# A change to a kernel

A Trainium2 kernel in Tile. Each change is traced through the code before it is run; then its result is given, and at the end why.

## The inputs

From the reference program:

~~~python
D_MODEL = 2048
BATCH = 1
SEQ = 256
DEPTH = 1
N_HEADS = 16
QK_NOPE_DIM = 128
QK_ROPE_DIM = 64
QK_HEAD_DIM = QK_NOPE_DIM + QK_ROPE_DIM
V_HEAD_DIM = 128
Q_LORA_RANK = 512
KV_LORA_RANK = 512
MLA_WIDTH = N_HEADS * V_HEAD_DIM
ROPE_THETA = 10000.0
Q_BLOCK = 128
POOL_WINDOWS = (2, 4, 8, 16)
POOL_GROUPS = len(POOL_WINDOWS)
POOL_GROUP_DIM = 256
POOL_WIDTH = POOL_GROUPS * POOL_GROUP_DIM
N_BRANCHES = 2
RMS_EPS = 1e-6
LN_EPS = 1e-5
DEEPNORM_ALPHA = (2.0 * DEPTH) ** 0.25
DEEPNORM_BETA = (8.0 * DEPTH) ** -0.25
IN_SPLITS = (Q_LORA_RANK, KV_LORA_RANK + QK_ROPE_DIM, MLA_WIDTH, POOL_WIDTH, POOL_WIDTH, N_BRANCHES * D_MODEL)
IN_WIDTH = sum(IN_SPLITS)
IN_OFFSETS = tuple(sum(IN_SPLITS[:i + 1]) for i in range(len(IN_SPLITS) - 1))
kernel_name = 'hybrid_mla_pool_gated_deepnorm_adaln'
_drawn_inputs = setup_inputs
def setup_inputs(seed: int = 0) -> dict:
    key = jax.random.key(seed)
    ks = jax.random.split(key, 18)
    L, D = DEPTH, D_MODEL
    def nrm(k, shape, scale):
        return jax.random.normal(k, shape, jnp.float32) * scale
    return {
        'x': nrm(ks[0], (BATCH, SEQ, D), 1.0),
        'c': nrm(ks[1], (BATCH, D), 1.0),
        'positions': jnp.broadcast_to(jnp.arange(SEQ, dtype=jnp.int32), (BATCH, SEQ)),
        'w_ada': nrm(ks[2], (L, D, 3 * D), 0.1 * D ** -0.5),
        'b_ada': nrm(ks[3], (L, 3 * D), 0.01),
        'w_in': nrm(ks[4], (L, D, IN_WIDTH), D ** -0.5),
        'b_gates': nrm(ks[5], (L, N_BRANCHES * D), 0.01),
        'q_norm_g': 1.0 + nrm(ks[6], (L, Q_LORA_RANK), 0.01),
        'w_q_b': nrm(ks[7], (L, Q_LORA_RANK, N_HEADS * QK_HEAD_DIM), Q_LORA_RANK ** -0.5),
        'kv_norm_g': 1.0 + nrm(ks[8], (L, KV_LORA_RANK), 0.01),
        'w_kv_b': nrm(ks[9], (L, KV_LORA_RANK, N_HEADS * (QK_NOPE_DIM + V_HEAD_DIM)), KV_LORA_RANK ** -0.5),
        'w_mla_o': nrm(ks[10], (L, MLA_WIDTH, D), DEEPNORM_BETA * MLA_WIDTH ** -0.5),
        'w_pool_g': nrm(ks[11], (L, POOL_GROUPS, POOL_GROUP_DIM, POOL_GROUP_DIM), POOL_GROUP_DIM ** -0.5),
        'pool_scale': 1.0 + nrm(ks[12], (L, POOL_WIDTH), 0.02),
        'w_pool_o': nrm(ks[13], (L, POOL_WIDTH, D), DEEPNORM_BETA * POOL_WIDTH ** -0.5),
        'w_out': nrm(ks[14], (L, D, D), DEEPNORM_BETA * D ** -0.5),
        'ln_g': 1.0 + nrm(ks[15], (L, D), 0.01),
        'ln_b': nrm(ks[16], (L, D), 0.01),
    }
def setup_inputs(seed=0):
    import zlib
    import numpy as np
    out = dict(_drawn_inputs(seed))
    spreads = {}
    factors = {'c': 4.658,
     'w_ada': 4.42,
     'b_ada': 8.0,
     'b_gates': 21.408,
     'q_norm_g': 30.789,
     'w_q_b': 3.822,
     'kv_norm_g': 35.675,
     'pool_scale': 82.17,
     'ln_g': 158.225,
     'ln_b': 171.247}
    for name, (base, spread) in spreads.items():
        noise = np.random.default_rng([zlib.crc32(name.encode()), seed]).standard_normal(out[name].shape)
        drawn = base * np.exp(spread * noise) if base else spread * noise
        out[name] = __import__('jax').numpy.asarray(drawn.astype(out[name].dtype))
    for name, factor in factors.items():
        out[name] = (out[name] * factor).astype(out[name].dtype)
    return out
~~~

## The kernel

This version passes the check below.

~~~python
import math
from contextlib import ExitStack
import concourse.bass as bass
import concourse.tile as tile
from concourse import mybir
from concourse.masks import make_identity
from concourse._compat import with_exitstack
F32 = mybir.dt.float32
F32R = mybir.dt.float32r
I32 = mybir.dt.int32
AF = mybir.ActivationFunctionType
ALU = mybir.AluOpType
P = 128
D = 2048
S = 256
KT = D // P
H = 16
DN = 128
DR = 64
DQ = DN + DR
DV = 128
RANK = 512
RK = RANK // P
POOL_WINDOWS = (2, 4, 8, 16)
PAD = 16
RMS_EPS = 1e-6
LN_EPS = 1e-5
ALPHA = 2.0 ** 0.25
UNIT = 2048
HALF = UNIT // 2
RAWB = 5
HB = 4
NCHUNK = 27
NW = 8
SPL = 0
WA = (0.0, 0.0, 0.0)
WB = (0.85, 0.9, 0.85)
N0, N1, P0, P1, M0, M1 = 0.13, 0.5, 0.35, 0.8, 0.84, 0.92
NEG = -3.0e38
OFF_QKV = 0
OFF_KPE = 1024
OFF_MG = 1088
OFF_PI = 3136
OFF_PG = 4160
OFF_G = 5184
KGROUPS = ((0, 2), (2, 4), (6, 6), (12, 4))
@with_exitstack
def hybrid_layer(
    ctx: ExitStack,
    tc: tile.TileContext,
    x, c, positions, w_ada, b_ada, w_in, b_gates, q_norm_g, w_q_b, kv_norm_g, w_kv_b,
    w_mla_o, w_pool_g, pool_scale, w_pool_o, w_out, ln_g, ln_b, rope_const,
    out,
):
    nc = tc.nc
    V, A, T, G = nc.vector, nc.scalar, nc.tensor, nc.gpsimd
    x, out = x[0], out[0]
    w_ada, w_in = w_ada[0], w_in[0]
    w_q_b, w_kv_b, w_mla_o = w_q_b[0], w_kv_b[0], w_mla_o[0]
    w_pool_g, w_pool_o, w_out = w_pool_g[0], w_pool_o[0], w_out[0]
    const = ctx.enter_context(tc.tile_pool(name="const", bufs=1))
    stage = ctx.enter_context(tc.tile_pool(name="stage", bufs=2))
    chunk = ctx.enter_context(tc.tile_pool(name="chunk", bufs=NCHUNK))
    work = ctx.enter_context(tc.tile_pool(name="work", bufs=2))
    psum = ctx.enter_context(tc.tile_pool(name="psum", bufs=8, space=bass.MemoryType.PSUM))
    def bank():
        return psum.tile([P, 512], F32, tag="ps", name="ps")
    def wk(n, name, dt=F32):
        return work.tile([P, 512], dt, tag="W", name=name, bufs=NW)[:, :n]
    def ck(dt=F32, shape=(P, 4, S), name="ck"):
        return chunk.tile(list(shape), dt, tag="C", name=name)
    def split(src, hi, lo):
        A.activation(hi, src, AF.Copy)
        V.tensor_tensor(lo, src, hi.bitcast(F32), op=ALU.subtract)
    def mm3(ps, wh, wl, xh, xl, first, last):
        T.matmul(ps, lhsT=wh, rhs=xh, start=first, stop=False, skip_group_check=True)
        T.matmul(ps, lhsT=wh, rhs=xl, start=False, stop=False, skip_group_check=True)
        T.matmul(ps, lhsT=wl, rhs=xh, start=False, stop=last, skip_group_check=True)
    class Raw:
        def __init__(self, pieces, parts):
            self.pieces, self.left, self.tile = pieces, parts, None
        def fetch(self):
            self.tile = stage.tile([P, UNIT], F32, tag="raw", name="raw", bufs=RAWB)
            for dst, src in self.pieces(self.tile):
                nc.sync.dma_start(dst, src)
    class Job:
        def __init__(self, fn, raw=None, view=None, pool=None):
            self.fn, self.raw, self.view, self.pool, self.pair = fn, raw, view, pool, None
        def convert(self):
            src = self.view(self.raw.tile)
            n = math.prod(src.shape[1:])
            if self.pool == "C":
                hi, lo = [ck(F32R, shape=(P, HALF), name=n) for n in ("wh", "wl")]
            else:
                hi, lo = [stage.tile([P, HALF], F32R, tag=n, name=n, bufs=HB) for n in ("hi", "lo")]
            if len(src.shape) == 4:
                hi, lo = [w[:, :n].rearrange("p (a r b) -> p a r b", a=src.shape[1], r=src.shape[2]) for w in (hi, lo)]
                split(src, hi, lo)
                self.pair = [w.rearrange("p a r b -> p a (r b)") for w in (hi, lo)]
            else:
                hi, lo = [w[:, :n].rearrange("p (a b) -> p a b", a=src.shape[1]) for w in (hi, lo)]
                split(src, hi, lo)
                self.pair = (hi, lo)
    def execute(jobs):
        events = []
        nxt, held = 0, 0
        for i, jb in enumerate(jobs):
            while nxt < len(jobs):
                j = jobs[nxt]
                if j.view is None:
                    if j.raw is not None:
                        events.append((1, nxt))
                    nxt += 1
                    continue
                if j.pool is None:
                    if held >= HB:
                        break
                    held += 1
                events.append((0, nxt))
                nxt += 1
            if jb.raw is None or jb.view is not None:
                events.append((1, i))
            if jb.view is not None and jb.pool is None:
                held -= 1
        order, seen = [], set()
        for kind, i in events:
            r = jobs[i].raw
            if r is not None and id(r) not in seen:
                seen.add(id(r))
                order.append(r)
        f, live = 0, 0
        for kind, i in events:
            jb = jobs[i]
            while f < len(order) and live < RAWB:
                order[f].fetch()
                f += 1
                live += 1
            if kind == 0:
                jb.convert()
            else:
                jb.fn(*(jb.pair or ((jb.raw.tile,) if jb.raw is not None and jb.view is None else ())))
                jb.pair = None
            if jb.raw is not None and (kind == 0 or jb.view is None):
                jb.raw.left -= 1
                if jb.raw.left == 0:
                    live -= 1
    def weave(main, *others):
        res = []
        n = len(main)
        marks = []
        for lst, a, b in others:
            for q, jb in enumerate(lst):
                marks.append((n * (a + (b - a) * (q + 1) / len(lst)), len(marks), jb))
        marks.sort(key=lambda m: m[:2])
        q = 0
        for i, jb in enumerate(main):
            res.append(jb)
            while q < len(marks) and marks[q][0] <= i + 1:
                res.append(marks[q][2])
                q += 1
        return res + [m[2] for m in marks[q:]]
    def todo(*fns):
        return [Job(f) for f in fns]
    def kview(src):
        return src.rearrange("(k p) n -> p k n", p=P)
    def block(src, nk, cols, fns, axis):
        n = nk * cols
        raw = Raw(lambda t: [(t[:, :n].rearrange("p (k n) -> p k n", k=nk), src)], len(fns))
        jobs = []
        for i, fn in enumerate(fns):
            def view(t, i=i):
                v = t[:, :n].rearrange("p (k n) -> p k n", k=nk)
                if axis == "c":
                    w = cols // len(fns)
                    return v[:, :, i * w:(i + 1) * w]
                w = nk // len(fns)
                return v[:, i * w:(i + 1) * w, :]
            jobs.append(Job(fn, raw, view))
        return jobs
    c_sb = const.tile([P, KT], F32, name="c_sb")
    nc.sync.dma_start(c_sb, c[0].rearrange("(p t) -> p t", t=KT))
    xt = []
    for t in range(2):
        for j in range(2):
            xx = stage.tile([P, HALF], F32, tag="lo", name="x0", bufs=HB)
            nc.sync.dma_start(xx, x[t * P:(t + 1) * P, j * HALF:(j + 1) * HALF])
            xt.append(xx)
    s_c = const.tile([P, KT], F32, name="s_c")
    A.activation(s_c, c_sb, AF.Silu)
    ident = const.tile([P, P], F32, name="ident")
    make_identity(nc, ident)
    ones = const.tile([P, P], F32, name="ones")
    V.memset(ones, 1.0)
    vecs = const.tile([P, P], F32, name="vecs")
    V.memset(vecs, 0.0)
    vT = const.tile([P, 80], F32, name="vT")
    VB_ADA, VB_G, VB_PS, VB_Q, VB_KV = 0, 32, 64, 72, 76
    def load_vecs():
        for o, n, src in (
            (VB_ADA, 32, b_ada[0, 0:2 * D]), (VB_G, 32, b_gates[0]), (VB_PS, 8, pool_scale[0]),
            (VB_Q, 4, q_norm_g[0]), (VB_KV, 4, kv_norm_g[0]),
        ):
            nc.sync.dma_start(vecs[o:o + n, :], src.rearrange("(r q) -> r q", q=P))
    mask = const.tile([P, 3, P], F32, name="mask")
    rcount = const.tile([P, 4, PAD], F32, name="rcount")
    def late_consts():
        G.memset(mask, 0.0)
        for j in (0, 2):
            G.affine_select(
                out=mask[:, j, :], in_=mask[:, j, :], pattern=[[-1, P]], compare_op=ALU.is_ge,
                fill=NEG, base=0, channel_multiplier=1,
            )
        for g, w in enumerate(POOL_WINDOWS):
            G.memset(rcount[:, g, :], 1.0 / w)
            for t in range(min(w - 1, PAD)):
                G.memset(rcount[:, g, t:t + 1], 1.0 / (t + 1))
    w_ada_v = w_ada.rearrange("(p t) e -> p t e", t=KT)
    mod_shift = const.tile([P, KT], F32, name="mod_shift")
    mod_scale = const.tile([P, KT], F32, name="mod_scale")
    nT, hh, hl = [], [], []
    def accumulate(accs, raw, per, ui):
        w = accs[0].shape[1]
        for i in range(per):
            t = ui * per + i
            src = raw[:, i * w:(i + 1) * w]
            acc = accs[t % 2]
            if t < 2:
                V.tensor_scalar(acc, src, s_c[:, t:t + 1], None, op0=ALU.mult)
            else:
                V.scalar_tensor_tensor(acc, src, s_c[:, t:t + 1], acc, op0=ALU.mult, op1=ALU.add)
    def ada_jobs(k0, nk):
        ncol = nk * P
        per = UNIT // (2 * ncol)
        nu = KT // per
        accs = []
        def unit(raw, ui):
            if ui == 0:
                for _ in range(2):
                    accs.append(ck(shape=(P, 1024), name="acc")[:, :2 * ncol] if nk > 2 else wk(2 * ncol, "acc"))
            accumulate(accs, raw, per, ui)
        def pieces(t, ui):
            rv = t[:, :per * 2 * ncol].rearrange("p (t s n) -> p t s n", t=per, s=2)
            return [
                (rv[:, :, i, :], w_ada_v[:, ui * per:(ui + 1) * per, i * D + k0 * P:i * D + (k0 + nk) * P])
                for i in range(2)
            ]
        def finish():
            V.tensor_tensor(accs[0], accs[0], accs[1], op=ALU.add)
            pa = bank()
            for j in range(2 * nk):
                T.matmul(pa[:, j:j + 1], lhsT=accs[0][:, j * P:(j + 1) * P], rhs=ones[:, 0:1], start=True, stop=True)
            V.tensor_tensor(
                mod_shift[:, k0:k0 + nk], pa[:, 0:nk], vT[:, VB_ADA + k0:VB_ADA + k0 + nk], op=ALU.add,
            )
            V.scalar_tensor_tensor(
                mod_scale[:, k0:k0 + nk], pa[:, nk:2 * nk], 1.0,
                vT[:, VB_ADA + KT + k0:VB_ADA + KT + k0 + nk], op0=ALU.add, op1=ALU.add,
            )
            for k in range(k0, k0 + nk):
                h = nT[k // 4][:, k % 4, :]
                A.activation(h, h, AF.Identity, scale=mod_scale[:, k:k + 1], bias=mod_shift[:, k:k + 1])
            k = k0
            while k < k0 + nk:
                e = min(k0 + nk, (k // 4 + 1) * 4)
                if k // 4 == len(hh):
                    hh.append(ck(F32R, name="hh"))
                    hl.append(ck(F32R, name="hl"))
                sl = slice(k % 4, k % 4 + e - k)
                split(nT[k // 4][:, sl, :], hh[k // 4][:, sl, :], hl[k // 4][:, sl, :])
                k = e
        return [
            Job(lambda r, ui=ui: unit(r, ui), Raw(lambda t, ui=ui: pieces(t, ui), 1)) for ui in range(nu)
        ] + todo(finish)
    def rstd_steps(dst, var, eps, ve, t):
        def a():
            V.tensor_scalar(ve, var, eps, None, op0=ALU.add)
            A.activation(t, ve, AF.Sqrt)
            V.reciprocal(dst, t)
        def b():
            V.tensor_tensor(t, dst, dst, op=ALU.mult)
            V.tensor_tensor(t, t, ve, op=ALU.mult)
            V.tensor_scalar(t, t, -0.5, 1.5, op0=ALU.mult, op1=ALU.add)
            V.tensor_tensor(dst, dst, t, op=ALU.mult)
        return a, b
    def ln_stats(stats):
        mv = work.tile([P, 8], F32, tag="mv", name="mv")
        V.bn_aggr(mv[:, 0:2], stats.rearrange("p a b -> p (a b)"))
        for f in rstd_steps(mv[:, 2:3], mv[:, 1:2], LN_EPS, mv[:, 3:4], mv[:, 4:5]):
            f()
        return mv[:, 0:1], mv[:, 2:3]
    def input_norm():
        load_vecs()
        for t in range(2):
            st = work.tile([P, 4, 6], F32, tag="bns", name="bns")
            for j in range(4):
                V.bn_stats(st[:, j, :], xt[2 * t + j // 2][:, (j % 2) * 512:(j % 2 + 1) * 512])
            mu, rs = ln_stats(st)
            nmr = work.tile([P, 1], F32, tag="nmr", name="nmr")
            V.tensor_scalar(nmr, mu, rs, -1.0, op0=ALU.mult, op1=ALU.mult)
            for j in range(2):
                xx = xt[2 * t + j]
                A.activation(xx, xx, AF.Identity, scale=rs, bias=nmr)
        pv = bank()
        T.transpose(pv[:, :P], vecs, ident)
        A.copy(vT, pv[:, :80])
        for q in range(4):
            nT.append(ck(name="nT"))
            for t in range(2):
                pt = bank()
                for j in range(4):
                    k = q * 4 + j
                    T.transpose(
                        pt[:, j * P:(j + 1) * P], xt[2 * t + k // 8][:, (k % 8) * P:(k % 8 + 1) * P], ident,
                    )
                A.copy(nT[q][:, :, t * P:(t + 1) * P], pt.rearrange("p (j n) -> p j n", j=4))
    def hsl(tiles, k):
        return tiles[k // 4][:, k % 4, :]
    reg = {n: [] for n in ("qkv", "pi", "pg", "gp", "mg", "gm")}
    OFFS = {"qkv": OFF_QKV, "pi": OFF_PI, "pg": OFF_PG, "gp": OFF_G + D, "mg": OFF_MG, "gm": OFF_G}
    w_in_v = kview(w_in)
    def dest(name, f, n):
        while len(reg[name]) <= f // 4:
            reg[name].append(ck(name=name))
        return reg[name][f // 4][:, f % 4:f % 4 + n, :]
    def post(name, f, src):
        dst = dest(name, f, src.shape[1])
        if name in ("mg", "pg"):
            A.activation(dst, src, AF.Silu)
        else:
            b = VB_G + (16 if name == "gp" else 0) + f
            for i in range(src.shape[1]):
                A.activation(dst[:, i, :], src[:, i, :], AF.Sigmoid, bias=vT[:, b + i:b + i + 1])
    def win_jobs(name, k0, nk, first, last):
        half = HALF // (nk * P)
        nft = 8 if name in ("qkv", "pi", "pg") else 16
        open_ps = {}
        def fn(wh, wl, f0):
            for fi in range(half):
                f = f0 + fi
                if f % 2 == 0:
                    open_ps[0] = bank()
                ps = open_ps[0]
                o = (f % 2) * S
                for k in range(nk):
                    mm3(
                        ps[:, o:o + S], wh[:, k, fi * P:(fi + 1) * P], wl[:, k, fi * P:(fi + 1) * P],
                        hsl(hh, k0 + k), hsl(hl, k0 + k), k == 0, k == nk - 1,
                    )
                if f % 2 == 1:
                    dst = dest(name, f - 1, 2)
                    pv = ps.rearrange("p (a n) -> p a n", a=2)
                    if first:
                        A.copy(dst, pv)
                    else:
                        V.tensor_tensor(dst, pv, dst, op=ALU.add)
                    if last and name not in ("qkv", "pi"):
                        post(name, f - 1, dst)
        jobs = []
        step = UNIT // (nk * P) // half * half
        for f0 in range(0, nft, step):
            col = OFFS[name] + f0 * P
            n = min(step, nft - f0)
            jobs += block(
                w_in_v[:, k0:k0 + nk, col:col + n * P], nk, n * P,
                [lambda a, b, f=f0 + i: fn(a, b, f) for i in range(0, n, half)], "c",
            )
        return jobs
    def proj_T(wv, nkt, col, xh, xl, done):
        banks = {}
        def fn(wh, wl, kc, b):
            if kc == 0:
                banks[b] = bank()
            for i in range(2):
                for k in range(4):
                    mm3(
                        banks[b][:, i * S:(i + 1) * S], wh[:, k, i * P:(i + 1) * P], wl[:, k, i * P:(i + 1) * P],
                        xh[kc][:, k, :], xl[kc][:, k, :], kc == 0 and k == 0 and i == 0,
                        kc == nkt // 4 - 1 and k == 3,
                    )
            if kc == nkt // 4 - 1:
                done(b, banks[b].rearrange("p (a n) -> p a n", a=2))
        jobs = []
        for kc in range(nkt // 4):
            jobs += block(
                wv[:, kc * 4:(kc + 1) * 4, col:col + 512], 4, 512,
                [lambda a, b, q=q, kc=kc: fn(a, b, kc, q) for q in range(2)], "c",
            )
        return jobs
    kpe = [const.tile([P, S], F32, name=f"kpe{i}") for i in range(2)]
    cos_t = const.tile([P, S], F32, name="cos_t")
    sin_t = const.tile([P, S], F32, name="sin_t")
    rc = const.tile([P, 2], F32, name="rc")
    rt = {}
    def rope_load():
        nc.sync.dma_start(rc, rope_const)
        rt["pos"] = wk(S, "pos", I32)
        nc.sync.dma_start(rt["pos"], positions[0:1, :].broadcast_to([P, S]))
    def parts3(v):
        res = []
        for _ in range(2):
            m, e = math.frexp(v)
            q = math.ldexp(math.floor(m * 2 ** 11), e - 11)
            res.append(q)
            v -= q
        res.append(v)
        return res
    def rope_tables():
        rtile = ck(name="rt")
        ang, kk, wrap = [rtile[:, i, :] for i in range(3)]
        V.tensor_copy(ang, rt["pos"])
        V.tensor_scalar(ang, ang, rc[:, 0:1], None, op0=ALU.mult)
        two_pi = 2.0 * math.pi
        magic = 1.5 * 2.0 ** 23
        for period in (two_pi * 4096.0, two_pi):
            V.tensor_scalar(kk, ang, 1.0 / period, magic, op0=ALU.mult, op1=ALU.add)
            V.tensor_scalar(kk, kk, magic, None, op0=ALU.subtract)
            for part in parts3(period):
                V.scalar_tensor_tensor(ang, kk, -part, ang, op0=ALU.mult, op1=ALU.add)
        V.tensor_scalar(kk, ang, math.pi / 2.0, None, op0=ALU.add)
        V.tensor_scalar(wrap, kk, math.pi, two_pi, op0=ALU.is_gt, op1=ALU.mult)
        V.tensor_tensor(kk, kk, wrap, op=ALU.subtract)
        for dst, src in ((sin_t, ang), (cos_t, kk)):
            V.tensor_scalar(src, src, 3.1415925, -3.1415925, op0=ALU.min, op1=ALU.max)
            A.activation(dst, src, AF.Sin)
        V.tensor_scalar(sin_t, sin_t, rc[:, 1:2], None, op0=ALU.mult)
    def rope(dst, ps, n):
        sw = wk(S, "sw")
        for b in range(n // 64):
            for o in (0, 32):
                A.copy(sw[b * 64 + o:b * 64 + o + 32, :], ps[b * 64 + 32 - o:b * 64 + 64 - o, :])
        V.tensor_tensor(sw[:n], sw[:n], sin_t[:n], op=ALU.mult)
        V.tensor_tensor(dst, ps[:n], cos_t[:n], op=ALU.mult)
        V.tensor_tensor(dst, dst, sw[:n], op=ALU.add)
    def kpe_jobs():
        st = {}
        def fn(wh, wl, q):
            if q == 0:
                st[0] = bank()
            pk = st[0][:, :S]
            for k in range(KT // 2):
                kk = q * (KT // 2) + k
                mm3(pk, wh[:, k, :], wl[:, k, :], hsl(hh, kk), hsl(hl, kk), kk == 0, kk == KT - 1)
            if q == 1:
                both = wk(S, "kpe2")
                rope(both, pk, P)
                for i in range(2):
                    r, o = slice(64 * i, 64 * i + 64), slice(64 - 64 * i, 128 - 64 * i)
                    A.copy(kpe[i][r, :], both[r, :])
                    V.memset(kpe[i][o, :], 0.0)
        n = KT * DR
        raw = Raw(lambda t: [
            (t[:, :n].rearrange("p (k n) -> p k n", k=KT), w_in_v[:, :, OFF_KPE:OFF_KPE + DR])
        ], 2)
        def view(t, q):
            v = t[:, q * n // 2:(q + 1) * n // 2].rearrange("p (k r n) -> p k r n", r=1, n=DR)
            return v.broadcast_to([P, KT // 2, 2, DR])
        return [Job(lambda a, b, q=q: fn(a, b, q), raw, lambda t, q=q: view(t, q)) for q in range(2)]
    cn_h, cn_l = [], []
    nm = {}
    def norm_jobs():
        def sq(i):
            if i == 0:
                nm["ps"] = bank()
            t = ck(name="sq")
            A.activation(t, reg["qkv"][i], AF.Square)
            for f in range(RK):
                T.matmul(
                    nm["ps"][:, i * S:(i + 1) * S], lhsT=ones, rhs=t[:, f, :], start=f == 0, stop=f == RK - 1,
                )
        def mean():
            nm["r"] = [wk(512, "mr") for _ in range(4)]
            V.tensor_scalar(nm["r"][0], nm["ps"], 1.0 / RANK, None, op0=ALU.mult)
        def rs(i):
            r = nm["r"]
            rstd_steps(r[1], r[0], RMS_EPS, r[2], r[3])[i]()
        def scale_(i, f0):
            vb = (VB_Q, VB_KV)[i]
            q = reg["qkv"][i]
            for f in (f0, f0 + 1):
                V.scalar_tensor_tensor(
                    q[:, f, :], nm["r"][1][:, i * S:(i + 1) * S], vT[:, vb + f:vb + f + 1], q[:, f, :],
                    op0=ALU.mult, op1=ALU.mult,
                )
        def parts(i):
            cn_h.append(ck(F32R, name="cn_h"))
            cn_l.append(ck(F32R, name="cn_l"))
            split(reg["qkv"][i], cn_h[i], cn_l[i])
        fns = [lambda: sq(0), lambda: sq(1), mean, lambda: rs(0), lambda: rs(1)]
        for i in range(2):
            fns += [lambda i=i: scale_(i, 0), lambda i=i: scale_(i, 2), lambda i=i: parts(i)]
        return todo(*fns)
    pl_h, pl_l, zp_h, zp_l = [], [], [], []
    pst = {}
    def pool_jobs():
        def window(g, i):
            ug = reg["pi"][g // 2][:, 2 * (g % 2):2 * (g % 2) + 2, :]
            src = pst["src"] if i else ug
            sh = 1 << i
            nx = wk(512, "win").rearrange("p (a n) -> p a n", a=2)
            V.tensor_tensor(nx[:, :, sh:], src[:, :, sh:], src[:, :, :S - sh], op=ALU.add)
            V.tensor_copy(nx[:, :, :sh], src[:, :, :sh])
            pst["src"] = nx
        def mean(g, w):
            fs = slice(2 * (g % 2), 2 * (g % 2) + 2)
            ug = reg["pi"][g // 2][:, fs, :]
            if g % 2 == 0:
                pst["pl"] = ck(name="pl")
            dst, src = pst["pl"][:, fs, :], pst["src"]
            V.scalar_tensor_tensor(
                dst[:, :, PAD:], src[:, :, PAD:], 1.0 / w, ug[:, :, PAD:], op0=ALU.mult, op1=ALU.subtract,
            )
            V.tensor_tensor(
                dst[:, :, :PAD], src[:, :, :PAD], rcount[:, g:g + 1, :].broadcast_to([P, 2, PAD]), op=ALU.mult,
            )
            V.tensor_tensor(dst[:, :, :PAD], dst[:, :, :PAD], ug[:, :, :PAD], op=ALU.subtract)
        def parts():
            pl_h.append(ck(F32R, name="pl_h"))
            pl_l.append(ck(F32R, name="pl_l"))
            split(pst["pl"], pl_h[-1], pl_l[-1])
        fns = []
        for g, w in enumerate(POOL_WINDOWS):
            fns += [lambda g=g, i=i: window(g, i) for i in range(g + 1)]
            fns += [lambda g=g, w=w: mean(g, w)]
            if g % 2 == 1:
                fns += [parts]
        return todo(*fns)
    def mix_jobs():
        def fn(wh, wl, i):
            zp = ck(name="zp")
            for g in range(2):
                ps = bank()
                for o in range(2):
                    for k in range(2):
                        j = 2 * g + k
                        mm3(
                            ps[:, o * S:(o + 1) * S], wh[:, j, o * P:(o + 1) * P], wl[:, j, o * P:(o + 1) * P],
                            pl_h[i][:, j, :], pl_l[i][:, j, :], k == 0, k == 1,
                        )
                for o in range(2):
                    j = 2 * g + o
                    f = 4 * i + j
                    V.scalar_tensor_tensor(
                        zp[:, j, :], ps[:, o * S:(o + 1) * S], vT[:, VB_PS + f:VB_PS + f + 1],
                        reg["pg"][i][:, j, :], op0=ALU.mult, op1=ALU.mult,
                    )
            zp_h.append(ck(F32R, name="zp_h"))
            zp_l.append(ck(F32R, name="zp_l"))
            split(zp, zp_h[i], zp_l[i])
        return block(
            w_pool_g.rearrange("g (k p) n -> p (g k) n", p=P), 8, 256,
            [lambda a, b, q=q: fn(a, b, q) for q in range(2)], "k",
        )
    w_pool_o_v, w_mla_o_v, w_out_v = kview(w_pool_o), kview(w_mla_o), kview(w_out)
    def pool_out(cb):
        def done(b, ps):
            dst = reg["gp"][cb][:, 2 * b:2 * b + 2, :]
            V.tensor_tensor(dst, ps, dst, op=ALU.mult)
        return proj_T(w_pool_o_v, 8, cb * 512, zp_h, zp_l, done)
    def gate_mla(cb):
        return proj_T(w_in_v, KT, OFF_G + cb * 512, hh, hl, lambda b, ps: post("gm", 4 * cb + 2 * b, ps))
    w_q_v, w_kv_v = kview(w_q_b), kview(w_kv_b)
    z_h, z_l = [], []
    scale = float(DQ) ** -0.5
    def latent_jobs(qt, cur):
        def feats(wh, wl, i, dst):
            ps = bank()
            for a in range(2):
                for k in range(RK):
                    o = 2 * k + a
                    mm3(ps[:, a * S:(a + 1) * S], wh[:, o, :], wl[:, o, :], cn_h[i][:, k, :], cn_l[i][:, k, :],
                        k == 0, k == RK - 1)
            A.copy(dst, ps.rearrange("p (a n) -> p a n", a=2))
        def q_nope(wh, wl, pr):
            if pr == 0:
                cur["qn"] = ck(name="qn")
            feats(wh, wl, 0, cur["qn"][:, 2 * pr:2 * pr + 2, :])
        def q_rope(wh, wl, pr):
            if pr == 0:
                cur["qp"] = wk(512, "qp").rearrange("p (a n) -> p a n", a=2)
            ps = bank()
            for k in range(RK):
                w = [v[:, 2 * k:2 * k + 2, :].rearrange("p a b -> p (a b)") for v in (wh, wl)]
                mm3(ps[:, :S], w[0], w[1], cn_h[0][:, k, :], cn_l[0][:, k, :], k == 0, k == RK - 1)
            rope(cur["qp"][:, pr, :], ps[:, :S], P)
        def k_nope(wh, wl, pr):
            if pr == 0:
                cur["kn"] = ck(name="kn")
            feats(wh, wl, 1, cur["kn"][:, 2 * pr:2 * pr + 2, :])
        def values(wh, wl, pr):
            if pr == 0:
                cur["vn"] = ck(shape=(P, 2, 4, DV), name="vn")
            ps = bank()
            for t in range(2):
                o = ps[:, t * 256:(t + 1) * 256]
                for k in range(RK):
                    w = [v[:, 2 * k:2 * k + 2, :].rearrange("p a b -> p (a b)") for v in (wh, wl)]
                    xh = cn_h[1][:, k, t * P:(t + 1) * P]
                    xl = cn_l[1][:, k, t * P:(t + 1) * P]
                    T.matmul(o, lhsT=xh, rhs=w[0], start=k == 0, stop=False, skip_group_check=True)
                    T.matmul(o, lhsT=xh, rhs=w[1], start=False, stop=False, skip_group_check=True)
                    T.matmul(o, lhsT=xl, rhs=w[0], start=False, stop=k == RK - 1, skip_group_check=True)
            A.copy(cur["vn"][:, :, 2 * pr:2 * pr + 2, :], ps.rearrange("p (t h d) -> p t h d", t=2, h=2))
        jobs = []
        for pr in range(2):
            hd = qt * 4 + pr * 2
            for wv, w, cuts, fns in (
                (w_q_v, DQ, (0, DN, DQ), (q_nope, q_rope)), (w_kv_v, DN + DV, (0, DN, DN + DV), (k_nope, values)),
            ):
                n = RK * 2 * w
                raw = Raw(
                    lambda t, wv=wv, w=w, n=n, hd=hd: [
                        (t[:, :n].rearrange("p (k n) -> p k n", k=RK), wv[:, :, hd * w:(hd + 2) * w]),
                    ], 2,
                )
                for i in range(2):
                    def view(t, n=n, w=w, c0=cuts[i], c1=cuts[i + 1]):
                        return t[:, :n].rearrange("p (g d) -> p g d", d=w)[:, :, c0:c1]
                    jobs.append(Job(lambda a, b, f=fns[i], pr=pr: f(a, b, pr), raw, view))
        return jobs
    def attend_jobs(qt, cur):
        probs, ys, zz = {}, {}, {}
        m2 = mask.rearrange("p a n -> p (a n)")
        tiles = ((0, slice(0, P)), (1, slice(P, 3 * P)))
        def scores(i):
            qn, kn, qp = cur["qn"], cur["kn"], cur["qp"]
            ps = bank()
            for t, sl in tiles:
                nk = P * (t + 1)
                T.matmul(ps[:, sl], lhsT=qn[:, i, t * P:(t + 1) * P], rhs=kn[:, i, :nk], start=True, stop=False)
                T.matmul(
                    ps[:, sl], lhsT=qp[:, i // 2, t * P:(t + 1) * P], rhs=kpe[i % 2][:, :nk], start=False, stop=True,
                )
            sb = wk(3 * P, "sb")
            st = work.tile([P, 4], F32, tag="st", name="st", bufs=4)
            for t, sl in tiles:
                V.tensor_tensor_reduce(
                    out=sb[:, sl], in0=ps[:, sl], in1=m2[:, sl], scale=-scale, scalar=3.0e38,
                    op0=ALU.add, op1=ALU.min, accum_out=st[:, t:t + 1],
                )
                A.activation(
                    sb[:, sl], sb[:, sl], AF.Exp, bias=st[:, t:t + 1], scale=-1.0, accum_out=st[:, 2 + t:3 + t],
                )
            probs[i] = sb, st
        def normal(i):
            sb, st = probs[i]
            V.reciprocal(st[:, 2:4], st[:, 2:4])
            for t, sl in tiles:
                V.tensor_scalar(sb[:, sl], sb[:, sl], st[:, 2 + t:3 + t], None, op0=ALU.mult)
        def transp(i):
            sb, st = probs.pop(i)
            pt = bank()
            for j in range(3):
                T.transpose(pt[:, j * P:(j + 1) * P], sb[:, j * P:(j + 1) * P], ident)
            pT = wk(3 * P, "pT")
            A.copy(pT, pt[:, :3 * P])
            probs[i] = pT
        def values(i):
            pT = probs.pop(i)
            if i == 0:
                zz["f"] = ck(name="zf")
                z_h.append(ck(F32R, name="zh"))
                z_l.append(ck(F32R, name="zl"))
            if i % 2 == 0:
                ys[0] = bank()
            o = (i % 2) * S
            py, vn = ys[0], cur["vn"]
            T.matmul(py[:, o:o + S], lhsT=vn[:, 0, i, :], rhs=pT[:, :S], start=True, stop=False, skip_group_check=True)
            T.matmul(
                py[:, o + P:o + S], lhsT=vn[:, 1, i, :], rhs=pT[:, S:], start=False, stop=True, skip_group_check=True,
            )
            if i % 2 == 1:
                sl = slice(i - 1, i + 1)
                zf = zz["f"]
                V.tensor_tensor(
                    zf[:, sl, :], py.rearrange("p (a n) -> p a n", a=2), reg["mg"][qt][:, sl, :], op=ALU.mult,
                )
                split(zf[:, sl, :], z_h[qt][:, sl, :], z_l[qt][:, sl, :])
        return scores, normal, transp, values
    g1 = []
    def gate_jobs(cb):
        accs = []
        def unit(raw, ui):
            if ui == 0:
                accs.extend((wk(512, "acc"), wk(512, "acc"), wk(512, "brow")[0:1]))
                nc.sync.dma_start(accs[2], b_ada[0:1, 2 * D + cb * 512:2 * D + (cb + 1) * 512])
            accumulate(accs, raw, 4, ui)
        def finish():
            V.tensor_tensor(accs[0], accs[0], accs[1], op=ALU.add)
            brow = accs[2]
            V.tensor_tensor(accs[0][0:1], accs[0][0:1], brow, op=ALU.add)
            if cb % 2 == 0:
                g1.append(ck(shape=(P, 2, 512), name="g1"))
            ps = bank()
            T.matmul(ps, lhsT=ones, rhs=accs[0], start=True, stop=True)
            A.activation(g1[cb // 2][:, cb % 2, :], ps, AF.Identity, bias=ones[:, 0:1])
        cs = slice(2 * D + cb * 512, 2 * D + (cb + 1) * 512)
        return [
            Job(
                lambda r, ui=ui: unit(r, ui),
                Raw(lambda t, ui=ui: [
                    (t.rearrange("p (t n) -> p t n", t=4), w_ada_v[:, ui * 4:(ui + 1) * 4, cs]),
                ], 1),
            ) for ui in range(4)
        ] + todo(finish)
    mh, ml = [], []
    def mla_out(cb):
        def done(b, ps):
            if b == 0:
                mh.append(ck(F32R, name="mh"))
                ml.append(ck(F32R, name="ml"))
            sl = slice(2 * b, 2 * b + 2)
            m = reg["gm"][cb][:, sl, :]
            V.tensor_tensor(m, ps, m, op=ALU.mult)
            V.tensor_tensor(m, m, reg["gp"][cb][:, sl, :], op=ALU.add)
            split(m, mh[cb][:, sl, :], ml[cb][:, sl, :])
        return proj_T(w_mla_o_v, KT, cb * 512, z_h, z_l, done)
    fin = {}
    def final_loads():
        fin["u"] = [[ck(shape=(P, 2, 512), name="ua") for _ in range(2)] for _ in range(2)]
        fin["g"] = [ck(shape=(P, 2, 512), name="lg") for _ in range(2)]
        fin["b"] = [ck(shape=(P, 2, 512), name="lb") for _ in range(2)]
        fin["s"] = [work.tile([P, 4 + t, 6], F32, tag=f"fs{t}", name=f"fs{t}", bufs=1) for t in range(2)]
        for j in range(2):
            cs = slice(j * 1024, (j + 1) * 1024)
            for t in range(2):
                nc.sync.dma_start(fin["u"][t][j].rearrange("p a n -> p (a n)"), x[t * P:(t + 1) * P, cs])
            nc.sync.dma_start(fin["g"][j].rearrange("p a n -> p (a n)"), ln_g[0:1, cs].broadcast_to([P, 1024]))
            nc.sync.dma_start(fin["b"][j].rearrange("p a n -> p (a n)"), ln_b[0:1, cs].broadcast_to([P, 1024]))
    def residual(t, cb, ps, c0=0, c1=512, si=None):
        n = c1 - c0
        tmp = wk(n, "tmp")
        V.tensor_tensor(tmp, ps[:, :n], g1[cb // 2][:, cb % 2, c0:c1], op=ALU.mult)
        uc = fin["u"][t][cb // 2][:, cb % 2, c0:c1]
        V.scalar_tensor_tensor(uc, uc, ALPHA, tmp, op0=ALU.mult, op1=ALU.add)
        V.bn_stats(fin["s"][t][:, cb if si is None else si, :], uc)
    def closing_norm(t):
        mu, rs = ln_stats(fin["s"][t])
        order = (0, 1, 2, 3)
        for j in order:
            uc = fin["u"][t][j // 2][:, j % 2, :]
            V.scalar_tensor_tensor(uc, uc, mu, fin["g"][j // 2][:, j % 2, :], op0=ALU.subtract, op1=ALU.mult)
        for j in order:
            uc = fin["u"][t][j // 2][:, j % 2, :]
            bc = fin["b"][j // 2][:, j % 2, :]
            if t == 0 or j < SPL:
                A.activation(uc, uc, AF.Copy, scale=rs)
                G.tensor_tensor(uc, uc, bc, op=ALU.add)
            else:
                V.scalar_tensor_tensor(uc, uc, rs, bc, op0=ALU.mult, op1=ALU.add)
            nc.sync.dma_start(out[t * P:(t + 1) * P, j * 512:(j + 1) * 512], uc)
    def out_mm(ps, t, kc, k0, wh, wl, first, last):
        for k in range(2):
            xh = mh[kc][:, k0 + k, t * P:(t + 1) * P]
            xl = ml[kc][:, k0 + k, t * P:(t + 1) * P]
            T.matmul(ps, lhsT=xh, rhs=wh[:, k, :], start=first and k == 0, stop=False)
            T.matmul(ps, lhsT=xh, rhs=wl[:, k, :], start=False, stop=False)
            T.matmul(ps, lhsT=xl, rhs=wh[:, k, :], start=False, stop=last and k == 1)
    def out_jobs(cb):
        banks = {}
        keep = []
        def fn(wh, wl, kc, kh):
            if kc == 0 and kh == 0:
                banks[0] = bank()
                if cb < 3:
                    banks[1] = bank()
            first, last = kc == 0 and kh == 0, kc == 3 and kh == 1
            out_mm(banks[0], 0, kc, 2 * kh, wh, wl, first, last)
            if cb < 3:
                out_mm(banks[1], 1, kc, 2 * kh, wh, wl, first, last)
            else:
                keep.append((kc, kh, wh, wl, first, last))
            if last:
                residual(0, cb, banks[0])
                if cb < 3:
                    residual(1, cb, banks[1])
                else:
                    closing_norm(0)
                    for q in range(2):
                        c0, c1 = 256 * q, 256 * q + 256
                        ps = bank()
                        for kc, kh, wh, wl, first, last in keep:
                            out_mm(ps[:, :256], 1, kc, 2 * kh, wh[:, :, c0:c1], wl[:, :, c0:c1], first, last)
                        residual(1, cb, ps, c0, c1, 3 + q)
                    closing_norm(1)
        jobs = []
        for kc in range(4):
            jobs += block(
                w_out_v[:, kc * 4:(kc + 1) * 4, cb * 512:(cb + 1) * 512], 4, 512,
                [lambda a, b, q=q, kc=kc: fn(a, b, kc, q) for q in range(2)], "k",
            )
        if cb == 3:
            for jb in jobs[:4]:
                jb.pool = "C"
        return jobs
    ADA = ((0, 2), (2, 4), (6, 4), (10, 2), (12, 4))
    J = []
    first = ada_jobs(*ADA[0])
    input_norm()
    J += first + todo(late_consts, rope_load)
    names = ("qkv", "pi", "pg", "gp", "mg", "gm")
    nxt = 1
    NG = len(KGROUPS)
    for gi, (k0, nk) in enumerate(KGROUPS):
        seq = {n: win_jobs(n, k0, nk, gi == 0, gi == NG - 1) for n in names}
        if gi < NG - 1:
            main = [j for n in names for j in seq[n]]
            end = KGROUPS[gi + 1][0] + KGROUPS[gi + 1][1]
            ada = []
            while nxt < len(ADA) and ADA[nxt][0] < end:
                ada += ada_jobs(*ADA[nxt])
                nxt += 1
            extra = [(todo(rope_tables), 0.4, 0.5)] if gi == NG - 2 else []
            J += weave(main, (ada, WA[gi], WB[gi]), *extra)
        else:
            main = [j for n in names for j in seq[n]]
            w = len(seq["qkv"]) / len(main)
            J += weave(main, (norm_jobs(), N0, N1), (kpe_jobs(), 0.55, 0.56), (pool_jobs(), P0, P1), (mix_jobs(), M0, M1))
    po = [j for cb in range(4) for j in pool_out(cb)]
    mo = [mla_out(cb) for cb in range(4)]
    cur = {}
    J += latent_jobs(0, cur)
    for qt in range(4):
        scores, normal, transp, values = attend_jobs(qt, cur)
        cur = {}
        npo = 3
        if qt < 3:
            fill = weave(latent_jobs(qt + 1, cur), (po[:npo], 0.0, 1.0))
            po = po[npo:]
        else:
            fill = po + mo[0][:6]
            mo[0] = mo[0][6:]
        steps = []
        for s_ in range(4 + 3):
            for f, d in ((scores, 0), (normal, 1), (transp, 2), (values, 3)):
                if 0 <= s_ - d < 4:
                    steps.append(Job(lambda f=f, i=s_ - d: f(i)))
        gj = gate_jobs(qt - 1) if qt in (1, 2, 3) else []
        J += weave(fill, (steps, 0.0, 1.0), *([(gj[:-1], 0.0, 0.5), (gj[-1:], 0.9, 1.0)] if gj else []))
    gj = gate_jobs(3)
    J += weave([j for m in mo for j in m], (gj[:-1], 0.2, 0.7), (gj[-1:], 0.85, 0.86))
    for cb in range(4):
        J += weave(out_jobs(cb), (todo(final_loads) if cb == 0 else [], 0.0, 0.5))
    execute(J)
_INS = ['x', 'c', 'positions', 'w_ada', 'b_ada', 'w_in', 'b_gates', 'q_norm_g', 'w_q_b', 'kv_norm_g', 'w_kv_b',
        'w_mla_o', 'w_pool_g', 'pool_scale', 'w_pool_o', 'w_out', 'ln_g', 'ln_b']
_OUTS = [((1, 256, 2048), 'float32')]
def _rope_const():
    import numpy as np
    f = (10000.0 ** (-np.arange(0, DR, 2, dtype=np.float64) / DR)).astype(np.float32)
    inv = np.tile(f, 4)
    sign = np.tile(np.repeat(np.array([-1.0, 1.0], np.float32), 32), 2)
    return np.ascontiguousarray(np.stack([inv, sign], axis=1))
def kernel(**inputs):
    import numpy as _np
    import concourse.bacc as _bacc
    import concourse.tile as _tile
    from concourse import mybir as _mybir
    from concourse.bass_utils import run_bass_kernel_spmd as _run
    nc = _bacc.Bacc("TRN2", target_bir_lowering=False, num_devices=1)
    arrays, args = {}, []
    feeds = [(name, _np.ascontiguousarray(inputs[name])) for name in _INS] + [("rope_const", _rope_const())]
    for name, a in feeds:
        arrays[f"in_{name}_dram"] = a
        args.append(nc.dram_tensor(f"in_{name}_dram", a.shape, _mybir.dt.from_np(a.dtype), kind="ExternalInput").ap())
    for i, (shape, dtype) in enumerate(_OUTS):
        dt = _mybir.dt.from_np(_np.dtype(dtype))
        args.append(nc.dram_tensor(f"out_{i}_dram", shape, dt, kind="ExternalOutput").ap())
    with _tile.TileContext(nc) as tc:
        hybrid_layer(tc, *args)
    r = _run(nc, [arrays], core_ids=[0])
    return r.results[0]["out_0_dram"]
~~~

## The check

Each version is built for the chip and then run in the instruction-level simulator with its race detector on. The run must end, and the outputs must be finite and agree with the reference within bounds. A version can fail by a data race, a semaphore race, a deadlock, NaN or inf, wrong values, a read of memory that it has not written, or a refusal by the build. The simulator fills memory that was never written with NaN and refuses most reads of bytes that still belong to an earlier tile. Tile gives a tile its slot at its first write; tiles of one tag take their slots in the order in which the code first writes them, while other ready work may be reordered; a deadlock over slots is found when the kernel is built.

## Change 1, to the kernel above

~~~diff
--- before.py
+++ after.py
@@ -32,7 +32,6 @@
 HB = 4
 NCHUNK = 27
 NW = 8
-SPL = 0
 WA = (0.0, 0.0, 0.0)
 WB = (0.85, 0.9, 0.85)
 N0, N1, P0, P1, M0, M1 = 0.13, 0.5, 0.35, 0.8, 0.84, 0.92
@@ -219,12 +218,12 @@
     mod_scale = const.tile([P, KT], F32, name="mod_scale")
     nT, hh, hl = [], [], []
     def accumulate(accs, raw, per, ui):
-        w = accs[0].shape[1]
+        w, na = accs[0].shape[1], min(len(accs), 2)
         for i in range(per):
             t = ui * per + i
             src = raw[:, i * w:(i + 1) * w]
-            acc = accs[t % 2]
-            if t < 2:
+            acc = accs[t % na]
+            if t < na:
                 V.tensor_scalar(acc, src, s_c[:, t:t + 1], None, op0=ALU.mult)
             else:
                 V.scalar_tensor_tensor(acc, src, s_c[:, t:t + 1], acc, op0=ALU.mult, op1=ALU.add)
@@ -235,17 +234,19 @@
         accs = []
         def unit(raw, ui):
             if ui == 0:
-                for _ in range(2):
+                for _ in range(2 if k0 else 1):
                     accs.append(ck(shape=(P, 1024), name="acc")[:, :2 * ncol] if nk > 2 else wk(2 * ncol, "acc"))
             accumulate(accs, raw, per, ui)
         def pieces(t, ui):
             rv = t[:, :per * 2 * ncol].rearrange("p (t s n) -> p t s n", t=per, s=2)
+            st = per if k0 else per // 2
             return [
-                (rv[:, :, i, :], w_ada_v[:, ui * per:(ui + 1) * per, i * D + k0 * P:i * D + (k0 + nk) * P])
-                for i in range(2)
+                (rv[:, a:a + st, i, :], w_ada_v[:, ui * per + a:ui * per + a + st, i * D + k0 * P:i * D + (k0 + nk) * P])
+                for a in range(0, per, st) for i in range(2)
             ]
         def finish():
-            V.tensor_tensor(accs[0], accs[0], accs[1], op=ALU.add)
+            if len(accs) == 2:
+                V.tensor_tensor(accs[0], accs[0], accs[1], op=ALU.add)
             pa = bank()
             for j in range(2 * nk):
                 T.matmul(pa[:, j:j + 1], lhsT=accs[0][:, j * P:(j + 1) * P], rhs=ones[:, 0:1], start=True, stop=True)
@@ -258,7 +259,11 @@
             )
             for k in range(k0, k0 + nk):
                 h = nT[k // 4][:, k % 4, :]
-                A.activation(h, h, AF.Identity, scale=mod_scale[:, k:k + 1], bias=mod_shift[:, k:k + 1])
+                sc, sh = mod_scale[:, k:k + 1], mod_shift[:, k:k + 1]
+                if k0 == 0:
+                    V.tensor_scalar(h, h, sc, sh, op0=ALU.mult, op1=ALU.add)
+                else:
+                    A.activation(h, h, AF.Identity, scale=sc, bias=sh)
             k = k0
             while k < k0 + nk:
                 e = min(k0 + nk, (k // 4 + 1) * 4)
@@ -735,14 +740,13 @@
         V.bn_stats(fin["s"][t][:, cb if si is None else si, :], uc)
     def closing_norm(t):
         mu, rs = ln_stats(fin["s"][t])
-        order = (0, 1, 2, 3)
-        for j in order:
+        for j in range(4):
             uc = fin["u"][t][j // 2][:, j % 2, :]
             V.scalar_tensor_tensor(uc, uc, mu, fin["g"][j // 2][:, j % 2, :], op0=ALU.subtract, op1=ALU.mult)
-        for j in order:
+        for j in range(4):
             uc = fin["u"][t][j // 2][:, j % 2, :]
             bc = fin["b"][j // 2][:, j % 2, :]
-            if t == 0 or j < SPL:
+            if t == 0:
                 A.activation(uc, uc, AF.Copy, scale=rs)
                 G.tensor_tensor(uc, uc, bc, op=ALU.add)
             else:
@@ -795,8 +799,13 @@
     ADA = ((0, 2), (2, 4), (6, 4), (10, 2), (12, 4))
     J = []
     first = ada_jobs(*ADA[0])
+    for jb in first[:-1]:
+        jb.raw.fetch()
     input_norm()
-    J += first + todo(late_consts, rope_load)
+    for jb in first[:-1]:
+        jb.fn(jb.raw.tile)
+    first[-1].fn()
+    J += todo(late_consts, rope_load)
     names = ("qkv", "pi", "pg", "gp", "mg", "gm")
     nxt = 1
     NG = len(KGROUPS)
~~~

### Trace

1. The diff, hunk by hunk.
 - `SPL = 0` is deleted.
 - `accumulate` takes `na = min(len(accs), 2)` and uses it for both the accumulator index and the initialising test.
 - `unit` in `ada_jobs` allocates one accumulator for `k0 == 0` (tag "W") and two otherwise.
 - `pieces` splits the t range in half for `k0 == 0`, giving four DMAs into one "raw" tile.
 - `finish` skips the sum of accumulators when there is only one. It modulates `nT` on Vector with `V.tensor_scalar` for `k0 == 0`.
 - `closing_norm` uses `range(4)` and `if t == 0`.
 - At the bottom, the first group's four raws are fetched before `input_norm()`. Its units and `finish` are traced directly after it, outside `execute`.

2. `SPL` and `order`. The only reader of `SPL` was `if t == 0 or j < SPL`. With 0 and j in 0..3 the second term was always false, so `if t == 0` is equal. `range(4)` equals `(0, 1, 2, 3)`. No other line names either of them.

3. `accumulate`, first group. `ADA[0]` is (0, 2): ncol = 256, per = 2048 // 512 = 4, nu = 16 // 4 = 4. `accs` holds one [128, 512] tile, so w = 512 and na = 1.
 - Trip ui=0, i=0: t=0, `acc = accs[0]`, `t < 1`, so `V.tensor_scalar` writes the whole tile.
 - i=1: t=1, `scalar_tensor_tensor` adds to it.
 - Middle trip ui=2, i=1: t=9, src = raw[:, 512:1024], scalar `s_c[:, 9:10]`.
 - Last trip ui=3, i=3: t=15, src = raw[:, 1536:2048].
 All 16 terms land in the tile and no unwritten byte is read. The order of summation changes only fp32 rounding.

4. `accumulate`, other callers. Does the three-element list in `gate_jobs` (acc, acc, brow) make the index reach `brow`? `min(3, 2)` is 2, so indices stay 0 and 1, and `t < 2` initialises both. The other ada groups have two accumulators, so na = 2, as before.

5. `pieces`. For k0=0, st = 4 // 2 = 2. The pairs (a, i) are (0,0), (0,1), (2,0), (2,1). The destination `rv[:, a:a+2, i, :]` is [128, 2, 256] and the source `w_ada_v[:, ui*4+a : ui*4+a+2, i*2048 : i*2048+256]` is [128, 2, 256]. At ui=3, a=2 the source rows are 14:16, within KT=16. The four pieces cover t 0..3 times s 0..1 times 256 = 2048 elements, the whole raw tile, and the destinations are disjoint. For (2, 4), per = 2, st = 2 and `range(0, 2, 2)` yields only 0. For (10, 2), per = 4, st = 4 and again only a=0. Those are the former transfers. The partition stays in dim 0 of the SBUF pattern.

6. `finish` with one accumulator. `if len(accs) == 2` is false, and `accs[0]` already holds the sum. The four matmuls j=0..3 take `accs[0][:, j*128:(j+1)*128]`. Columns 0:256 are shift and 256:512 are scale, because the layout per t is (s, n). `pa[:, 0:2]` feeds `mod_shift` and `pa[:, 2:4]` feeds `mod_scale`, which matches the layout.

7. `V.tensor_scalar(h, h, sc, sh, op0=mult, op1=add)`. The operands are h [128, 256] fp32 in SBUF and two [128, 1] fp32 pointer scalars in SBUF. The Trainium skill's VectorE page asks that two pointer scalars share a dtype, and both are fp32.
 - Is the in-place form safe in a 2-port mode? That page warns of partial overlap. Here input and output are the same pattern, so each port writes exactly the positions it read, and nothing is shifted.
 - Its neighbour on Vector is the `mod_scale` write just before, consumed as a scalar. The same page says the DRAIN alone does not make that read safe. These are Tile-tracked tiles outside any critical section, so Tile records the read-after-write and emits the semaphore.
 - Two roundings replace one fused rounding, about 1e-7 relative.
 All start partitions are 0, so no quadrant mismatch arises.

8. Names at the direct calls. Does `first[-1].fn()` run before something it needs exists? It comes after every `def` in the function body.
 - `nT` gets four entries in `input_norm`.
 - `vT` is written there by `A.copy(vT, pv[:, :80])`, after `load_vecs`.
 - `s_c`, `ones` and `ident` are written above.
 - `hh` and `hl` are empty, so `k // 4 == len(hh)` (0 == 0) appends one pair, and slice 0:2 is written. `KGROUPS[0]` is (0, 2) and reads only k=0, 1. Slices 2:4 are written by the finish of `ADA[1]` before group (2, 4) reads them.
 The unit jobs are called as `jb.fn(jb.raw.tile)`, and `raw.tile` was set by `fetch`.

9. Slots of tag "raw", RAWB = 5. Four raws are first-written before `input_norm`. Then `execute` starts with live = 0 and fetches five more at its first event. Raw 5 takes the free slot. Raws 6 to 9 need the slots of raws 1 to 4. Does any reader of those come later in the trace than the fetch that wants the slot? Their readers are the `accumulate` instructions of step 3, traced before `execute`. They need only `s_c`, the raw and the accumulator. `s_c` comes from `c_sb`, whose DMA is first on the sync queue. So the waits resolve forwards. `left` is never decremented for the first four, but they are not in `order`, so the live count is not disturbed.

10. Sync queue order: c, the four x pieces, sixteen w_ada pieces into fresh slots, the vecs loads (waiting on `V.memset(vecs, 0.0)`), then the raws from `execute`. No DMA there waits on something that a later DMA on the queue feeds.

11. Slots of "C" and "W". The earlier lookahead in `execute` could trace the `ADA[1]` units, with their two `ck` accumulators, before hh and hl. The order is now nT x4, hh, hl, then acc x2. That is eight of 27 slots either way. The first write of hh[0] depends on nT and the first accumulator, never on the later accumulators. In "W" the first group takes one of 8 slots instead of two, and it is released by the matmuls of `finish`. `pos` follows as before.

12. Tag "lo", HB = 4, is filled by the four x tiles. The first conversions wait for the transposes in `input_norm`, which are traced earlier and need `ident`, PSUM banks and the nT copies. `finish` takes no "hi" or "lo" tile, so moving it ahead of the conversions closes no cycle. PSUM takes nine banks in `input_norm` and then `pa`. Each earlier bank is evacuated by an `A.copy` already traced, so eight slots suffice.

13. Job indices. `J` now begins with `late_consts` and `rope_load`. Both have `raw is None` and `view is None`, so the lookahead skips them and converts until held = 4, as before. Every later `(0, i)` event still precedes its `(1, i)`, and `late_consts` writes `mask` and `rcount` before their first readers.

14. Weighing. No step leaves a fault. The riskiest new access is the reuse of the raw slots by `execute`, whose live count ignores four tiles. It is closed by `jb.fn(jb.raw.tile)` being traced before `execute(J)`. Second is the in-place Vector modulation with freshly written pointer scalars, closed by Tile's dependency on `mod_scale` and `mod_shift`. Numerical change is at rounding level. The forecast is that the version passes.

Verdict before the run: it passes the check (chance of passing: 95 in 100).

### Result

The version passed the check.

## Why change 1 passed

A near version was refused by the build:

~~~text
AssertionError: tensor_scalar partition size mismatch: AP[0] has 1 partitions, AP[1] has 128 partitions
  line 140, in execute: jb.fn(*(jb.pair or ((jb.raw.tile,) if jb.raw is not None and jb.view is None else ())))
  line 704, in <lambda>: lambda r, ui=ui: unit(r, ui),
  line 691, in unit: accumulate(accs, raw, 4, ui)
  line 227, in accumulate: V.tensor_scalar(acc, src, s_c[:, t:t + 1], None, op0=ALU.mult)
~~~

From that version to this one:

~~~diff
--- before.py
+++ after.py
@@ -219,10 +219,10 @@
     nT, hh, hl = [], [], []
     def accumulate(accs, raw, per, ui):
-        w = accs[0].shape[1]
+        w, na = accs[0].shape[1], min(len(accs), 2)
         for i in range(per):
             t = ui * per + i
             src = raw[:, i * w:(i + 1) * w]
-            acc = accs[t % len(accs)]
-            if t < len(accs):
+            acc = accs[t % na]
+            if t < na:
                 V.tensor_scalar(acc, src, s_c[:, t:t + 1], None, op0=ALU.mult)
             else:
~~~

The place most easily broken is `accumulate`, which two callers share. The first `ada_jobs` group now passes one accumulator, so the function must take its count from the list. But `gate_jobs` passes three entries, two [128, 512] accumulators and `wk(512, "brow")[0:1]`, a one-partition row that holds the bias.

`w, na = accs[0].shape[1], min(len(accs), 2)` serves both. For the first group na is 1: t=0 initialises and t=1..15 add into the same tile. For the gate jobs na is 2, so `accs[t % na]` never reaches `brow`.

The near version used `accs[t % len(accs)]` and `if t < len(accs)`. In a gate unit, t=2 then picks `accs[2]` and still counts as an initialising trip. `V.tensor_scalar(acc, src, ...)` gets a 1-partition output and a 128-partition input. The message says exactly this, "AP[0] has 1 partitions, AP[1] has 128 partitions", with the call from `unit` at `accumulate(accs, raw, 4, ui)`. The deciding rule, equal partition counts in `tensor_scalar`, comes from the message.

The kernel before the change was protected by the fixed `accs[t % 2]` and `if t < 2`. The early fetches are kept right by `jb.fn(jb.raw.tile)`, traced before `execute(J)` asks for further raw slots.

The trace in hindsight. The forecast was right. Step 4 decided it: it asked whether the three-element list in `gate_jobs` could send the index to `brow`, and closed that with `min(3, 2)`.

Step 2 has one false statement: "No other line names either of them". `execute` has its own local `order` (`order, seen = [], set()`). It is a separate variable, so the equivalence in that step stands.

The recounts hold: 16 terms over four units, sixteen w_ada pieces, nine banks in `input_norm`, five raws fetched at the first event. The pass settles, for the build and the simulator, the slot doubts of steps 9, 11 and 12 and the Vector modulation of step 7. Behaviour on a chip was not run.

To carry over. When a shared helper changes from a fixed count to one taken from a list's length, list every caller and check what each list carries besides the items counted, here a one-partition bias row behind two accumulators.
